# A change to a kernel

A Trainium2 kernel in Tile. Each change is traced through the code before it is run; then its result is given, and at the end why.

## The inputs

From the reference program:

~~~python
D_MODEL = 1024
BATCH = 1
SEQ = 1024
DEPTH = 2
CTX_LEN = 256
GRID_W = 64
EPS = 1e-6
FOURIER_GROUPS = 4
FOURIER_GD = 64
FOURIER_W = FOURIER_GROUPS * FOURIER_GD
ATT_HEADS = 8
ATT_KV_HEADS = 2
ATT_GROUP = ATT_HEADS // ATT_KV_HEADS
HEAD_DIM = 64
ATT_W = ATT_HEADS * HEAD_DIM
ATT_KV_W = ATT_KV_HEADS * HEAD_DIM
HG_HEADS = 4
HG_DK = 64
HG_DV = 64
HG_W = HG_HEADS * HG_DK
MIX_W = FOURIER_W + ATT_W + HG_W
OFF_FOURIER = 0
OFF_Q = OFF_FOURIER + FOURIER_W
OFF_K = OFF_Q + ATT_W
OFF_V = OFF_K + ATT_KV_W
OFF_FF = OFF_V + ATT_KV_W
OFF_FB = OFF_FF + HG_W
OFF_I = OFF_FB + HG_W
OFF_HQ = OFF_I + HG_W
OFF_G = OFF_HQ + HG_W
PROJ_W = OFF_G + HG_W
D_FF = -(-8 * D_MODEL // (3 * 256)) * 256
ROPE_THETA = 10000.0
Q_BLOCK = 128
HG_CHUNK = 64
kernel_name = "hybrid_fourier_gqa_hgrn2_dit_prefix"
_drawn_inputs = setup_inputs
def setup_inputs(seed: int = 0) -> dict:
    key = jax.random.key(seed)
    ks = jax.random.split(key, 18)
    nrm = jax.random.normal
    f32 = jnp.float32
    return {
        "x": nrm(ks[0], (BATCH, SEQ, D_MODEL), f32),
        "c": nrm(ks[1], (BATCH, D_MODEL), f32),
        "ctx": nrm(ks[2], (BATCH, CTX_LEN, D_MODEL), f32),
        "c_ctx": nrm(ks[3], (D_MODEL,), f32),
        "w_ada": nrm(ks[4], (DEPTH, D_MODEL, 6 * D_MODEL), f32) * D_MODEL ** -0.5,
        "b_ada": nrm(ks[5], (DEPTH, 6 * D_MODEL), f32) * 0.02,
        "w_in": nrm(ks[6], (DEPTH, D_MODEL, PROJ_W), f32) * D_MODEL ** -0.5,
        "w_four": nrm(ks[7], (DEPTH, FOURIER_W, FOURIER_W), f32) * FOURIER_W ** -0.5,
        "q_norm": 1.0 + 0.02 * nrm(ks[8], (DEPTH, HEAD_DIM), f32),
        "k_norm": 1.0 + 0.02 * nrm(ks[9], (DEPTH, HEAD_DIM), f32),
        "hg_lb_logits": 0.5 * nrm(ks[10], (2, DEPTH, HG_W), f32),
        "hg_norm": 1.0 + 0.02 * nrm(ks[11], (DEPTH, HG_DV), f32),
        "w_out": nrm(ks[12], (DEPTH, MIX_W, D_MODEL), f32) * MIX_W ** -0.5,
        "w_gate": nrm(ks[13], (DEPTH, D_MODEL, D_FF), f32) * D_MODEL ** -0.5,
        "w_up": nrm(ks[14], (DEPTH, D_MODEL, D_FF), f32) * D_MODEL ** -0.5,
        "w_down": nrm(ks[15], (DEPTH, D_FF, D_MODEL), f32) * D_FF ** -0.5,
        "final_norm": 1.0 + 0.02 * nrm(ks[16], (D_MODEL,), f32),
    }
def setup_inputs(seed=0):
    import zlib
    import numpy as np
    out = dict(_drawn_inputs(seed))
    spreads = {}
    factors = {'ctx': 3.187, 'q_norm': 8.0, 'k_norm': 8.0, 'hg_norm': 8.0, 'final_norm': 2.841}
    for name, (base, spread) in spreads.items():
        noise = np.random.default_rng([zlib.crc32(name.encode()), seed]).standard_normal(out[name].shape)
        drawn = base * np.exp(spread * noise) if base else spread * noise
        out[name] = __import__('jax').numpy.asarray(drawn.astype(out[name].dtype))
    for name, factor in factors.items():
        out[name] = (out[name] * factor).astype(out[name].dtype)
    return out
~~~

## The kernel

This version passes the check below. Parts that the changes do not touch are left out, as marked.

~~~python
import itertools
from contextlib import ExitStack
import numpy as np
import concourse.bass as bass
import concourse.tile as tile
from concourse import mybir
from concourse._compat import with_exitstack
F32 = mybir.dt.float32
F32R = mybir.dt.float32r
U8 = mybir.dt.uint8
AF = mybir.ActivationFunctionType
ALU = mybir.AluOpType
AX = mybir.AxisListType
PSUM = bass.MemoryType.PSUM
P = 128
D = 1024
KD = 8
S = 1024
CTX = 256
T = S + CTX
DEPTH = 2
DFF = 2816
NFF = DFF // P
EPS = 1e-6
OFF_Q, OFF_K, OFF_V, OFF_FF, OFF_FB, OFF_I, OFF_HQ, OFF_G = 256, 768, 896, 1024, 1280, 1536, 1792, 2048
LEVELS = (32, 16, 8, 4, 2, 1)
MASK = {m: i for i, m in enumerate(LEVELS)}
# ... lines 28 to 67 left out
    for mm in LEVELS:
# ... lines 69 to 72 left out
RAWB = 2
WB = 2
WAB = 2
TB = 5
PAB = 6
ACB = 4
QAB = 8
PSB = {"mm": 2, "sc": 2, "mx": 2, "pv": 2}
AHEAD = 2
DELAY = 2
ORDER = (2, 3, 4, 6, 7, 0, 1, 5)
RATE = 1.2
CHUNKS = ((0, 256), (256, 512), (768, 512))
class Kern:
    def __init__(self, ctx, tc, I, C, out, dbg=None, stop=99):
        self.tc, self.nc, self.I, self.C, self.out = tc, tc.nc, I, C, out
        self.dbg = dbg or {}
        self.stop = stop
        E = ctx.enter_context
        self.cst = E(tc.tile_pool(name="cst", bufs=1))
        self.s5 = E(tc.tile_pool(name="s5", bufs=NS5))
        self.wp = E(tc.tile_pool(name="wp", bufs=3))
        self.tp = E(tc.tile_pool(name="tp", bufs=3))
        self.sp = E(tc.tile_pool(name="sp", bufs=4))
        self.pp = E(tc.tile_pool(name="pp", bufs=2, space=PSUM))
        self.dr = E(tc.tile_pool(name="dr", bufs=1, space=bass.MemoryType.DRAM))
        self.n = 0
    def five(self, name, dt=F32, shape=(P, T)):
        return self.s5.tile(list(shape), dt, tag="s5", name=name)
    def t2(self, name, dt=F32, tag="t2", bufs=TB):
        return self.tp.tile([P, 512], dt, tag=tag, name=name, bufs=bufs)
    def ps(self, tag, name, shape=(P, 512), dt=F32):
        return self.pp.tile(list(shape), dt, tag=tag, name=name, bufs=PSB[tag])
    def split(self, src, hi, lo):
        self.nc.scalar.copy(out=hi, in_=src)
        self.nc.vector.tensor_tensor(out=lo, in0=src, in1=hi, op=ALU.subtract)
    def mm3(self, out, terms):
        n = len(terms)
        for i, (lh, ll, rh, rl) in enumerate(terms):
            self.nc.tensor.matmul(out, lh, rh, start=(i == 0), stop=False)
            self.nc.tensor.matmul(out, lh, rl, start=False, stop=False)
            self.nc.tensor.matmul(out, ll, rh, start=False, stop=(i == n - 1))
    def dump(self, name, ap):
        if name in self.dbg:
            self.nc.sync.dma_start(out=self.dbg[name], in_=ap)
    def exp_ln_set(self, after=None):
        nc = self.nc
        load = mybir.InstLoadActFuncSet(name=nc.get_next_instruction_name(), engine=mybir.EngineType.Activation,
                                        act_func_set_id=6, ins=[], outs=[])
        with self.tc.issue_after(after) if after is not None else ExitStack():
            nc.scalar.add_instruction(load)
        return load
    def consts(self):
        nc, C, I = self.nc, self.C, self.I
# ... lines 127 to 130 left out
        self.c["ident"] = self.cst.tile([P, P], F32, name="c_ident")
# ... lines 132 to 134 left out
        nc.tensor.transpose(ptr[:, 0:16], cv, self.c["ident"][0:16, 0:16])
        sc32 = self.cst.tile([P, KD, 32], F32, name="sc32")
# ... lines 137 to 139 left out
        ones = self.cst.tile([P, P], F32, name="ones")
        nc.vector.memset(ones, 1.0)
        self.c["ones"] = ones
        eps = self.cst.tile([P, 1], F32, name="eps")
        nc.vector.memset(eps, EPS)
        self.eps = eps
    def vectors(self):
        nc, C, I = self.nc, self.C, self.I
        rows = self.t2("rows")[:, 0:P]
        nc.vector.memset(rows, 0.0)
        nc.sync.dma_start(out=rows[24:120], in_=I["b_ada"].rearrange("l (m p) -> (l m) p", p=P))
        nc.sync.dma_start(out=rows[16:24], in_=I["hg_lb_logits"].rearrange("a b (j p) -> (a b j) p", p=P))
        for i, nm in enumerate(("q_norm", "k_norm", "hg_norm")):
            for h in range(2):
                nc.sync.dma_start(out=rows[120 + 2 * i:122 + 2 * i, 64 * h:64 * h + 64], in_=I[nm])
        ptr = self.ps("mx", "ptr")
        nc.tensor.transpose(ptr[:, 0:P], rows, self.c["ident"])
        colv = self.cst.tile([P, P], F32, name="colv")
        nc.vector.tensor_copy(out=colv, in_=ptr[:, 0:P])
        self.colv = colv
        self.c["blk"] = self.cst.tile([P, P], F32, name="c_blk")
        nc.sync.dma_start(out=self.c["blk"], in_=C["blk"])
        self.c["masks"] = self.cst.tile([P, 6, 64], U8, name="c_masks")
        mi = self.t2("mi", mybir.dt.int32)[:, 0:384].rearrange("p (a b) -> p a b", b=64)
        nc.sync.dma_start(out=mi, in_=C["masks"])
        nc.vector.tensor_copy(out=self.c["masks"], in_=mi)
    def lower_bounds(self):
        nc = self.nc
        lg = self.colv[:, 16:24].rearrange("p (a b j) -> p a b j", a=2, b=2)
        self.lb = self.cst.tile([P, 2, 2], F32, name="lb")
        self.om = self.cst.tile([P, 2, 2], F32, name="om")
        self.lnom = self.cst.tile([P, 2, 2], F32, name="lnom")
        mxv = self.cst.tile([P, 2, 2], F32, name="lbmx")
        e = self.cst.tile([P, 2, 2, 2], F32, name="lbe")
        z = self.cst.tile([P, 2, 2, 2], F32, name="lbz")
        sm = self.cst.tile([P, 2, 2], F32, name="lbs")
        v = nc.vector
        v.tensor_tensor(out=mxv, in0=lg[:, :, 0], in1=lg[:, :, 1], op=ALU.max)
        for b in range(2):
            v.tensor_tensor(out=z[:, :, b], in0=lg[:, :, b], in1=mxv, op=ALU.subtract)
        nc.scalar.activation(out=e, in_=z, func=AF.Exp)
        v.tensor_tensor(out=sm, in0=e[:, :, 0], in1=e[:, :, 1], op=ALU.add)
        v.reciprocal(out=mxv, in_=sm)
        v.tensor_tensor(out=self.lb, in0=e[:, :, 1], in1=mxv, op=ALU.mult)
        v.tensor_tensor(out=self.om, in0=e[:, :, 0], in1=mxv, op=ALU.mult)
        nc.scalar.activation(out=sm, in_=sm, func=AF.Ln)
        v.tensor_tensor(out=self.lnom, in0=z[:, :, 0], in1=sm, op=ALU.subtract)
    def gain(self, nm, l):
        r = {"q_norm": 120, "k_norm": 122, "hg_norm": 124}[nm] + l
        return self.colv[:, r:r + 1]
    def ada(self, l, thirds=(0, 1, 2), tags=("wa",)):
        nc = self.nc
        if thirds[0] == 0:
            self.mod[l] = self.cst.tile([P, 6, KD, 2], F32, name=f"mod{l}")
        tag = itertools.cycle(tags)
        for a in thirds:
            acc = self.ps("pv", f"ada{l}_{a}")
            for k in range(KD):
                for q in range(4):
                    t = next(tag)
                    w = self.t2(f"wa{l}_{a}_{k}_{q}", tag=t, bufs={"wa": WAB, "pa": PAB, "acc": ACB}[t])
                    c0 = a * 2048 + q * 512
                    nc.sync.dma_start(out=w, in_=self.I["w_ada"][l, k * P:(k + 1) * P, c0:c0 + 512])
                    nc.tensor.matmul(acc[32 * q:32 * q + 32], self.sc32[:, k, :], w, start=(k == 0), stop=(k == KD - 1))
                yield
            rowsb = self.t2(f"adar{l}_{a}")
            nc.scalar.copy(out=rowsb, in_=acc)
            pt = self.ps("mx", f"adat{l}_{a}")
            for b in range(4):
                nc.tensor.transpose(pt[:, b * P:(b + 1) * P], rowsb[:, b * P:(b + 1) * P], self.c["ident"])
            src = pt.rearrange("p (b q r) -> p q b r", b=4, q=4)
            dst = self.mod[l].rearrange("p v (hh b) s -> p (v hh) b s", b=4)[:, 4 * a:4 * a + 4]
            bia = self.colv[:, 24 + 48 * l + 16 * a:24 + 48 * l + 16 * a + 16].rearrange("p (q b) -> p q b", b=4)
            for s in range(2):
                nc.vector.tensor_tensor(out=dst[:, :, :, s], in0=src[:, :, :, s], in1=bia, op=ALU.add)
            for vec in (1, 4):
                lo, hi = 2 * a, 2 * a + 2
                if lo <= vec < hi:
                    nc.vector.tensor_scalar(out=self.mod[l][:, vec], in0=self.mod[l][:, vec], scalar1=1.0, scalar2=None, op0=ALU.add)
            yield
    def rstd(self, ss, n, width, name):
        r = self.t2(name, tag="t2", bufs=TB)
        self.nc.scalar.activation(out=r[:, :n], in_=ss[:, :n], func=AF.Ln, scale=1.0 / width, bias=self.eps)
        self.nc.scalar.activation(out=r[:, :n], in_=r[:, :n], func=AF.Exp, scale=-0.5)
        return r
    def modulate(self, src, r, d, s, l, vsc, vsh, hi, lo):
        nc = self.nc
        n = src.shape[-1]
        sc, sh = self.mod[l][:, vsc, d, s:s + 1], self.mod[l][:, vsh, d, s:s + 1]
        u = self.t2("hf")[:, :n]
        nc.vector.scalar_tensor_tensor(out=u, in0=src, scalar=sc, in1=r, op0=ALU.mult, op1=ALU.mult)
        if d % 2:
            nc.scalar.activation(out=u, in_=u, func=AF.Identity, bias=sh)
            nc.scalar.copy(out=hi, in_=u)
            nc.gpsimd.tensor_tensor(out=lo, in0=u, in1=hi, op=ALU.subtract)
        else:
            nc.scalar.activation(out=hi, in_=u, func=AF.Identity, bias=sh)
            nc.vector.scalar_tensor_tensor(out=lo, in0=u, scalar=sh, in1=hi, op0=ALU.add, op1=ALU.subtract)
    def new_h(self, tag):
        self.hh = [self.five(f"{tag}hh{d}", F32R) for d in range(KD)]
        self.hl = [self.five(f"{tag}hl{d}", F32R) for d in range(KD)]
    def first_chunk(self, ci):
        nc, I = self.nc, self.I
        c0, n = CHUNKS[ci]
        xs = []
        for t in range(n // P):
            tok = c0 + t * P
            src = I["ctx"][0, tok:tok + P] if ci == 0 else I["x"][0, tok - CTX:tok - CTX + P]
            if ci < 2:
                xt = self.wp.tile([P, D], F32, tag=("raw", "wh", "wl")[tok // P % 3], name=f"xt{tok}", bufs=2)
                nc.sync.dma_start(out=xt, in_=src)
                xs.append([xt[:, 0:512], xt[:, 512:D]])
            else:
                xs.append([self.t2(f"xt{tok}{b}", tag="qa", bufs=QAB) for b in range(2)])
                for b in range(2):
                    nc.sync.dma_start(out=xs[-1][b], in_=src[:, b * 512:(b + 1) * 512])
        yield
        R = self.ps(("sc", "sc", "mx")[ci], f"fr{ci}")
        for t, xt in enumerate(xs):
            ss = self.sp.tile([P, 2], F32, name="fss")
            for b in range(2):
                nc.scalar.activation(out=self.t2("junk"), in_=xt[b], func=AF.Square, accum_out=ss[:, b:b + 1])
            r = self.sp.tile([P, 1], F32, name="fr")
            nc.vector.tensor_tensor(out=r, in0=ss[:, 0:1], in1=ss[:, 1:2], op=ALU.add)
            nc.scalar.activation(out=r, in_=r, func=AF.Ln, scale=1.0 / D, bias=self.eps)
            nc.scalar.activation(out=r, in_=r, func=AF.Exp, scale=-0.5)
            rb = self.t2("rb")[:, 0:P]
            nc.vector.tensor_scalar(out=rb, in0=self.c["ones"], scalar1=r, scalar2=None, op0=ALU.mult)
            nc.tensor.matmul(R[:, t * P:(t + 1) * P], rb, self.c["ident"])
        for d in range(KD):
            pt = self.ps("mm", f"xtp{ci}_{d}")
            for t, xt in enumerate(xs):
                nc.tensor.transpose(pt[:, t * P:(t + 1) * P], xt[d // 4][:, d % 4 * P:d % 4 * P + P], self.c["ident"])
            if d % 2:
                nc.scalar.copy(out=self.xT[d][:, c0:c0 + n], in_=pt[:, :n])
            else:
                nc.vector.tensor_copy(out=self.xT[d][:, c0:c0 + n], in_=pt[:, :n])
        nc.vector.tensor_copy(out=self.R[:, c0:c0 + n], in_=R[:, :n])
        yield
    def squares(self, acc, d, ci):
        nc = self.nc
        c0, n = CHUNKS[ci]
        x = self.xT[d][:, c0:c0 + n]
        if d == 0:
            nc.scalar.activation(out=acc[:, :n], in_=x, func=AF.Square)
            return
        sq = self.t2("sq")[:, :n]
        nc.scalar.activation(out=sq, in_=x, func=AF.Square)
        (nc.vector if d % 2 else nc.gpsimd).tensor_tensor(out=acc[:, :n], in0=acc[:, :n], in1=sq, op=ALU.add)
    def square_acc(self, ci):
        return self.t2(f"sqa{ci}", tag="acc", bufs=ACB)
    def square_sum(self, acc, ci):
        n = CHUNKS[ci][1]
        ss = self.ps("pv", f"ss{ci}")
        self.nc.tensor.matmul(ss[:, :n], self.c["ones"], acc[:, :n])
        return ss
    def norm_chunk(self, tag, l, vsc, vsh, ci, ss):
        self.modulate_chunk(l, vsc, vsh, ci, self.rstd(ss, CHUNKS[ci][1], D, f"{tag}r{ci}"))
    def modulate_chunk(self, l, vsc, vsh, ci, r):
        c0, n = CHUNKS[ci]
        for d in range(KD):
            cs = slice(c0, c0 + n)
            self.modulate(self.xT[d][:, cs], r[:, :n], d, 1 if ci == 0 else 0, l, vsc, vsh, self.hh[d][:, cs], self.hl[d][:, cs])
    def slab(self, src, name, width=P):
        nc = self.nc
        raw = self.wp.tile([P, KD, width], F32, tag="raw", name="r" + name, bufs=RAWB)
        nc.sync.dma_start(out=raw, in_=src)
        hi = self.wp.tile([P, KD, width], F32R, tag="wh", name="h" + name, bufs=WB)
        lo = self.wp.tile([P, KD, width], F32R, tag="wl", name="l" + name, bufs=WB)
        self.split(raw, hi, lo)
        return hi, lo
    def proj_slab(self, l, c0):
        return self.slab(self.I["w_in"][l, :, c0:c0 + P].rearrange("(k p) c -> p k c", p=P), f"win{l}_{c0}")
    def proj_chunk(self, l, c0, slab, ci, consume):
        hi, lo = slab
        t0, n = CHUNKS[ci]
        acc = self.ps("mm", f"u{l}_{c0}_{ci}")
        self.mm3(acc[:, :n], [(hi[:, k], lo[:, k], self.hh[k][:, t0:t0 + n], self.hl[k][:, t0:t0 + n]) for k in range(KD)])
        consume(ci, t0, n, acc[:, :n])
    def proj(self, l, c0, chunks, consume):
        slab = self.proj_slab(l, c0)
        for ci in chunks:
            self.proj_chunk(l, c0, slab, ci, consume)
    def qk_norm_rope(self, l, nm, ci, t0, n, acc, dst):
        nc = self.nc
        g = self.gain(nm, l)
        q = self.t2("qraw")
        nc.scalar.copy(out=q[:, :n], in_=acc)
        sq = self.t2("qsq")
        nc.scalar.activation(out=sq[:, :n], in_=acc, func=AF.Square)
        ss = self.ps("mx", "qss")
        nc.tensor.matmul(ss[:, :n], self.c["blk"], sq[:, :n])
        r = self.rstd(ss, n, 64, "qr")
        if ci == 0:
            nc.vector.scalar_tensor_tensor(out=dst, in0=q[:, :n], scalar=g, in1=r[:, :n], op0=ALU.mult, op1=ALU.mult)
            return
        x0 = t0 - CTX
        rot = self.ps("mx", "qrot")
        nc.tensor.matmul(rot[:, :n], self.permg[nm], q[:, :n])
        nc.vector.tensor_tensor(out=sq[:, :n], in0=rot[:, :n], in1=self.sin[:, x0:x0 + n], op=ALU.mult)
        nc.vector.scalar_tensor_tensor(out=q[:, :n], in0=q[:, :n], scalar=g, in1=self.cos[:, x0:x0 + n], op0=ALU.mult, op1=ALU.mult)
        nc.vector.tensor_tensor(out=q[:, :n], in0=q[:, :n], in1=sq[:, :n], op=ALU.add)
        nc.vector.tensor_tensor(out=dst, in0=q[:, :n], in1=r[:, :n], op=ALU.mult)
    def attention_setup(self, l):
        nc = self.nc
        self.cos = self.five(f"cos{l}", shape=(P, S))
        self.sin = self.five(f"sin{l}", shape=(P, S))
        nc.sync.dma_start(out=self.cos, in_=self.C["cos"])
        nc.sync.dma_start(out=self.sin, in_=self.C["sin"])
        self.permg = {}
        for nm in ("q_norm", "k_norm"):
            self.permg[nm] = self.sp.tile([P, P], F32, tag="pg" + nm, name=f"pg{nm}{l}", bufs=1)
            nc.sync.dma_start(out=self.permg[nm], in_=self.C["perm"])
            nc.vector.tensor_scalar(out=self.permg[nm], in0=self.permg[nm], scalar1=self.gain(nm, l), scalar2=None, op0=ALU.mult)
    def keys(self, l):
        nc = self.nc
# ... lines 356 to 359 left out
        def consume(ci, t0, n, acc):
            k = self.t2("kro")[:, :n]
            self.qk_norm_rope(l, "k_norm", ci, t0, n, acc, k)
            for g in range(2):
                own = slice(64 * g, 64 * g + 64)
                oth = slice(64 - 64 * g, P - 64 * g)
                nc.scalar.copy(out=self.K1[g][own, t0:t0 + n], in_=k[own])
                nc.vector.tensor_tensor(out=self.K1[g][oth, t0:t0 + n], in0=k[own], in1=self.K1[g][own, t0:t0 + n], op=ALU.subtract)
                nc.scalar.copy(out=self.K2[g][0:64, t0:t0 + n], in_=k[own])
        self.proj(l, OFF_K, (0, 1, 2), consume)
    def value_weights(self, l):
        nc = self.nc
        W = 384
        src = self.I["w_in"][l].rearrange("(k p) c -> p k c", p=P)
        wh = [self.t2(f"wvh{l}_{k}", F32R, tag="qa", bufs=QAB)[:, 0:W] for k in range(KD)]
        wl = [self.t2(f"wvl{l}_{k}", F32R, tag=("pa", "acc")[k // 6], bufs=(PAB, ACB)[k // 6])[:, 0:W] for k in range(KD)]
        for k in range(KD):
            raw = self.wp.tile([P, W], F32, tag="raw", name=f"rv{l}_{k}", bufs=RAWB)
            nc.sync.dma_start(out=raw[:, 0:P], in_=src[:, k, OFF_V:OFF_V + P])
            nc.sync.dma_start(out=raw[:, P:W], in_=src[:, k, OFF_I:OFF_I + 256])
            self.split(raw, wh[k], wl[k])
        self.wv = wh, wl
    def values(self, l):
        nc = self.nc
        W = 384
        wh, wl = self.wv
        if True:
            self.V = self.five(f"V{l}", shape=(P, 10, P))
        for t in range(10):
            acc = self.ps("mm", f"v{l}_{t}")
            ts = slice(t * P, (t + 1) * P)
            self.mm3(acc[:, :W], [(self.hh[k][:, ts], self.hl[k][:, ts], wh[k], wl[k]) for k in range(KD)])
            nc.scalar.copy(out=self.V[:, t], in_=acc[:, 0:P])
            vi = self.t2("vi")
            nc.vector.tensor_copy(out=vi[:, 0:256], in_=acc[:, P:W])
            nc.sync.dma_start(out=self.dv[t], in_=vi[:, 0:256])
    def queries(self, l, j):
        nc = self.nc
        def consume(ci, t0, n, acc):
            q = self.t2("qro")[:, :n]
            self.qk_norm_rope(l, "q_norm", ci, t0, n, acc, q)
            nc.sync.dma_start(out=self.dq[j][:, t0:t0 + n], in_=q)
        self.proj(l, OFF_Q + j * P, (0, 1, 2) if l == 0 else (1, 2), consume)
    def unit_prepare(self, l, i, j, ci, ops):
        nc = self.nc
        t0, n = CHUNKS[ci]
        g = j // 2
        q = self.t2("qf")[:, :n]
        nc.sync.dma_start(out=q, in_=self.dq[j][:, t0:t0 + n])
        if i == 0 or i % 2:
            Q1, Q2 = [[self.t2(f"Q{x}{a}", F32R, tag="qa", bufs=QAB)[:, :n] for a in range(2)] for x in range(2)]
        else:
            Q1, Q2 = [[t[:, a, :n] for a in range(2)] for t in
                      [self.wp.tile([P, 2, 512], F32R, tag=tag, name="Q" + tag, bufs=WB) for tag in ("wh", "wl")]]
# ... lines 414 to 422 left out
        mp = self.sp.tile([P, 8, 3], F32, tag="mp", name="mp", bufs=3)
# ... lines 424 to 431 left out
        if len(ranges) > 1:
            m = self.sp.tile([P, 8], F32, tag="m", name="m", bufs=3)
            nc.vector.tensor_reduce(out=m, in_=mp, axis=AX.X, op=ALU.max)
        pt = self.ps("mx", "mt")
        nc.tensor.transpose(pt[:2 * nt, 0:P], m, self.c["ident"])
        mh = self.sp.tile([8, 2, P], F32R, tag="mh", name="mh", bufs=2)
# ... lines 438 to 448 left out
        acc = [self.t2(f"acc{a}", tag="acc", bufs=ACB)[:, :n] for a in range(2)]
        add = [nc.gpsimd.tensor_tensor, nc.gpsimd.tensor_tensor]
        ps = []
# ... lines 452 to 456 left out
                    sc = self.ps("sc", "sc")
# ... lines 458 to 478 left out
    def unit_finish(self, j, ci, pv, acc):
        nc = self.nc
        n = CHUNKS[ci][1]
        sm = self.ps("mx", "sm")
        for a in range(2):
            nc.tensor.matmul(sm[64 * a:64 * a + 64, :n], self.c["ones"][:, 0:64], acc[a])
        r = self.t2("ar")[:, :n]
        nc.scalar.activation(out=r, in_=sm[:, :n], func=AF.Ln)
        nc.scalar.activation(out=r, in_=r, func=AF.Exp, scale=-1.0)
        nc.vector.tensor_tensor(out=r, in0=pv[:, :n], in1=r, op=ALU.mult)
        nc.sync.dma_start(out=self.dmix[2 + j, :, CHUNKS[ci][0]:CHUNKS[ci][0] + n], in_=r)
    def simple_out(self, idx):
        def consume(ci, t0, n, acc):
            u = self.t2("uo")
            self.nc.scalar.copy(out=u[:, :n], in_=acc)
            self.nc.sync.dma_start(out=self.du[idx][:, t0:t0 + n], in_=u[:, :n])
        return consume
    def log_sigmoid(self, acc, n):
        nc = self.nc
        a = self.t2("lsa")[:, :n]
        nc.scalar.activation(out=a, in_=acc, func=AF.Abs)
        nc.scalar.activation(out=a, in_=a, func=AF.Exp, scale=-1.0)
        nc.scalar.activation(out=a, in_=a, func=AF.Ln, bias=self.c["ones"][:, 0:1])
        nc.vector.scalar_tensor_tensor(out=a, in0=acc, scalar=0.0, in1=a, op0=ALU.min, op1=ALU.subtract)
        return a
    def gate_out(self, l, dr, j):
        nc = self.nc
        v = nc.vector
        def consume(ci, t0, n, acc):
            lf = self.log_sigmoid(acc, n)
            k = self.t2("gk")[:, :n]
            if l == 0:
                v.tensor_tensor(out=k, in0=lf, in1=acc, op=ALU.subtract)
            else:
                v.scalar_tensor_tensor(out=k, in0=lf, scalar=self.lnom[:, dr, j:j + 1], in1=acc, op0=ALU.add, op1=ALU.subtract)
            nc.scalar.activation(out=lf, in_=lf, func=AF.Exp)
            nc.scalar.activation(out=k, in_=k, func=AF.Exp)
            if l:
                v.tensor_scalar(out=lf, in0=lf, scalar1=self.om[:, dr, j:j + 1], scalar2=self.lb[:, dr, j:j + 1], op0=ALU.mult, op1=ALU.add)
            for nm, t in (("f", lf), ("k", k)):
                nc.sync.dma_start(out=self.dg[nm, dr, j][:, t0:t0 + n], in_=t)
        return consume
    def silu_out(self, j):
        nc = self.nc
        def consume(ci, t0, n, acc):
            lf = self.log_sigmoid(acc, n)
            nc.scalar.activation(out=lf, in_=lf, func=AF.Exp)
            nc.vector.tensor_tensor(out=lf, in0=acc, in1=lf, op=ALU.mult)
            nc.sync.dma_start(out=self.dsg[j][:, t0:t0 + n], in_=lf)
        return consume
    def hgrn(self, l, j):
# ... lines 530 to 533 left out
        hs = [slice(0, 64), slice(64, P)]
        def load(src, name, a=0):
            t = self.five(f"{name}{l}_{j}")
            nc.sync.dma_start(out=t[:, a:], in_=src[:, a:])
            return t
        V = [load(self.dg["k", dr, j], f"hk{dr}") for dr in range(2)]
# ... lines 540 to 543 left out
        W = {ci: self.five(f"W{l}_{j}{ci}", shape=(P, 2, CHUNKS[ci][1])) for ci in cis}
        at = {ci: self.five(f"at{l}_{j}{ci}", shape=(P, nbk[ci], P)) for ci in cis}
        for ci in cis:
            nc.gpsimd.memset(Vm[ci], 0.0)
        yield
        for ci in cis:
# ... lines 550 to 553 left out
            lp = self.ps("mm", "lp").rearrange("p (b t) -> p b t", t=64)
# ... lines 555 to 560 left out
        GG = [self.five(f"G{dr}{l}_{j}") for dr in range(2)]
        G = [x for x in f]
# ... lines 563 to 565 left out
        while m < P:
# ... lines 567 to 584 left out
                lp = self.ps("mm", "lp").rearrange("p (b t) -> p b t", t=64)
# ... lines 586 to 616 left out
            G = G2
# ... lines 618 to 623 left out
        for ci in cis:
# ... lines 625 to 628 left out
        ST = [self.five(f"ST{l}_{j}_{dr}", shape=(P, 10, P)) for dr in range(2)]
        for dr in range(2):
# ... lines 631 to 635 left out
                pt = self.ps("mm", "kdt").rearrange("p (c e) -> p c e", e=P)
                for x, c in enumerate(cc):
                    nc.tensor.transpose(pt[:, x], V[dr][:, c * P:(c + 1) * P], self.c["ident"])
                nc.scalar.copy(out=kt[:, i:i + len(cc)], in_=pt[:, :len(cc)])
                kv = self.ps("mm", "kv").rearrange("p (c e) -> p c e", e=P)
# ... lines 641 to 647 left out
        for ci in (0, 1, 2) if l == 0 else (1, 2):
            a, n = CHUNKS[ci]
            o = self.ps("mm", "ho")
# ... lines 651 to 661 left out
            ss = self.ps("mm", "oss")
# ... lines 663 to 668 left out
    def fourier(self, l):
# ... lines 670 to 673 left out
        AB = [[ABs[p][:, i] for p in range(2)] for i in range(2)]
# ... lines 675 to 679 left out
            pa = self.ps("mm", "pab")
# ... lines 681 to 685 left out
        U = []
# ... lines 687 to 693 left out
        for f in range(2):
            hi, lo = [], []
            for kt in range(2):
                raw = self.wp.tile([P, 4, 256], F32, tag="raw", name=f"dft{l}{f}{kt}", bufs=RAWB)
                nc.sync.dma_start(out=raw, in_=self.C["dft"][f, :, kt])
                hi.append(self.five(f"dfth{l}{f}{kt}", F32R, (P, 4, 256)))
                lo.append(self.five(f"dftl{l}{f}{kt}", F32R, (P, 4, 256)))
                self.split(raw, hi[kt], lo[kt])
            dft += [hi, lo]
        yield
        def pq(tok):
            acc = self.ps("mm", "pq")
            ts = slice(tok, tok + P)
            self.mm3(acc, [(U[i][0][:, ts], U[i][1][:, ts], AB[i][0], AB[i][1]) for i in range(2)])
            return acc
        def transform(Y, k2, scale, put):
            for ch in range(2):
                acc = self.ps("mm", "fo")
                terms = []
                for f in range(2):
                    cs = slice(f * 256 + ch * P, f * 256 + ch * P + P)
                    for kt in range(2):
                        terms.append((Y[kt][0][:, cs], Y[kt][1][:, cs], dft[2 * f][kt][:, k2], dft[2 * f + 1][kt][:, k2]))
                self.mm3(acc[:, 0:256], terms)
                put(ch, acc[:, 0:256], scale)
        if l == 0:
# ... lines 720 to 722 left out
            Y = [(Yh[:, kt], Yl[:, kt]) for kt in range(2)]
            def put(ch, acc, scale):
                o = self.t2("fco")
                nc.scalar.activation(out=o[:, 0:256], in_=acc, func=AF.Copy, scale=scale)
                nc.sync.dma_start(out=self.dmix[ch, :, 0:CTX], in_=o[:, 0:256])
            transform(Y, 0, 1.0 / 128, put)
            yield
        R = [[], [], [], []]
        for kt in range(2):
            za, zb, dd = two("za"), two("zb"), two("zd")
            for b in range(4):
                nc.scalar.copy(out=(za if b < 2 else zb)[:, b % 2], in_=pq(CTX + b * 256 + kt * P))
            v.tensor_tensor(out=dd, in0=za, in1=zb, op=ALU.subtract)
            v.tensor_tensor(out=za, in0=za, in1=zb, op=ALU.add)
# ... lines 737 to 740 left out
            A, B = slice(0, 256), slice(256, 512)
# ... lines 742 to 745 left out
            for par, y in ((0, even), (1, odd)):
                h, lo = two(f"yh{par}", F32R), two(f"yl{par}", F32R)
                self.split(y, h, lo)
                for i in range(2):
                    R[par + 2 * i].append((h[:, i], lo[:, i]))
            yield
        O = [self.five(f"fo{l}{ch}", shape=(P, 256, 4)) for ch in range(2)]
        def put(k2):
            def f(ch, acc, scale):
                nc.scalar.activation(out=O[ch][:, :, k2], in_=acc, func=AF.Copy, scale=scale)
            return f
        for k2 in range(4):
            transform(R[k2], k2, 1.0 / 256, put(k2))
            yield
        for ch in range(2):
            nc.sync.dma_start(out=self.dmix[ch, :, CTX:], in_=O[ch].rearrange("p a b -> p (a b)"))
    def out_proj(self, l):
        nc = self.nc
        chunks = (0, 1, 2) if l == 0 else (1, 2)
        t0 = 0 if l == 0 else CTX
        mh = [self.five(f"mh{l}_{k}", F32R) for k in range(KD)]
        ml = [self.five(f"ml{l}_{k}", F32R) for k in range(KD)]
        ss = {ci: self.square_acc(ci) for ci in chunks}
        self.xT = []
        def load():
            d = len(self.xT)
            self.xT.append(self.five(f"xT{l}_{d}"))
            nc.sync.dma_start(out=self.xT[d][:, t0:], in_=self.dx[l][d][:, t0:])
        for ci in chunks:
            for k in ORDER:
                c0, n = CHUNKS[ci]
                m = self.t2("mixf")
                nc.sync.dma_start(out=m[:, :n], in_=self.dmix[k, :, c0:c0 + n])
                self.split(m[:, :n], mh[k][:, c0:c0 + n], ml[k][:, c0:c0 + n])
            if ci < 2:
                load()
        for d in range(KD):
            if d >= len(self.xT):
                load()
            hi, lo = self.slab(self.I["w_out"][l, :, d * P:(d + 1) * P].rearrange("(k p) c -> p k c", p=P), f"wo{l}_{d}")
            for ci in chunks:
                c0, n = CHUNKS[ci]
                acc = self.ps("mm", "oacc")
                self.mm3(acc[:, :n], [(hi[:, k], lo[:, k], mh[k][:, c0:c0 + n], ml[k][:, c0:c0 + n]) for k in ORDER])
                self.add_residual(l, 2, d, ci, acc)
                self.squares(ss[ci], d, ci)
        return ss
    def add_residual(self, l, vec, d, ci, acc):
        c0, n = CHUNKS[ci]
        s = 1 if ci == 0 else 0
        x = self.xT[d][:, c0:c0 + n]
        self.nc.vector.scalar_tensor_tensor(out=x, in0=acc[:, :n], scalar=self.mod[l][:, vec, d, s:s + 1], in1=x, op0=ALU.mult, op1=ALU.add)
    def ffn(self, l, bg, after):
        nc = self.nc
        I = self.I
        chunks = (0, 1, 2) if l == 0 else (1, 2)
        for g in range(NFF // 2):
            A = {}
            for i in range(2):
                f0 = (2 * g + i) * P
                gh, gl = self.slab(I["w_gate"][l, :, f0:f0 + P].rearrange("(k p) c -> p k c", p=P), f"wg{l}_{f0}")
                uh, ul = self.slab(I["w_up"][l, :, f0:f0 + P].rearrange("(k p) c -> p k c", p=P), f"wu{l}_{f0}")
                for ci in chunks:
                    c0, n = CHUNKS[ci]
                    cs = slice(c0, c0 + n)
                    pg, pu = self.ps("mm", "pg"), self.ps("sc", "pu")
                    self.mm3(pg[:, :n], [(gh[:, k], gl[:, k], self.hh[k][:, cs], self.hl[k][:, cs]) for k in range(KD)])
                    self.mm3(pu[:, :n], [(uh[:, k], ul[:, k], self.hh[k][:, cs], self.hl[k][:, cs]) for k in range(KD)])
                    sg = self.t2("sg")
                    self.last_silu = nc.scalar.activation(out=sg[:, :n], in_=pg[:, :n], func=AF.Silu).ins
                    nc.vector.tensor_tensor(out=sg[:, :n], in0=pu[:, :n], in1=sg[:, :n], op=ALU.mult)
                    tag, bufs = (("qa", QAB), ("pa", PAB))[i]
                    A[i, ci] = [self.t2(f"a{p}", F32R, tag=tag, bufs=bufs)[:, :n] for p in "hl"]
                    self.split(sg[:, :n], *A[i, ci])
                    next(bg, None)
            dn = []
            for i in range(2):
                f0 = (2 * g + i) * P
                dn.append(self.slab(I["w_down"][l, f0:f0 + P, :].rearrange("p (k c) -> p k c", c=P), f"wd{l}_{f0}"))
            last = g == NFF // 2 - 1
            if last:
                self.load = load = self.exp_ln_set(self.last_silu)
            def down(ci, d):
                acc = self.ps("mx", "fd")
                n = CHUNKS[ci][1]
                self.mm3(acc[:, :n], [(dn[i][0][:, d], dn[i][1][:, d], *A[i, ci]) for i in range(2)])
                self.add_residual(l, 5, d, ci, acc)
            if not last:
                for d in range(KD):
                    for ci in chunks:
                        down(ci, d)
                continue
            for ci in chunks:
                ss = self.square_acc(ci) if l + 1 < DEPTH else None
                for d in range(KD):
                    down(ci, d)
                    if ss is not None:
                        self.squares(ss, d, ci)
                with self.tc.issue_after(load):
                    after(ci, ss)
    def final(self, ci):
        nc = self.nc
        if ci == 1:
            self.gf = [self.t2(f"gf{b}", tag="acc", bufs=ACB) for b in range(2)]
            for b in range(2):
                nc.sync.dma_start(out=self.gf[b], in_=self.I["final_norm"][b * 512:(b + 1) * 512].rearrange("(o d) -> o d", o=1).to_broadcast([P, 512]))
        gf = self.gf
        for t in range(4 * ci - 4, 4 * ci):
            xt = self.wp.tile([P, D], F32, tag="raw", name=f"xo{t}", bufs=RAWB)
            ss = self.sp.tile([P, 2], F32, name="oss2")
            for b in range(2):
                pt = self.ps("mm", "xop")
                for d in range(4):
                    nc.tensor.transpose(pt[:, d * P:(d + 1) * P], self.xT[4 * b + d][:, CTX + t * P:CTX + (t + 1) * P], self.c["ident"])
                nc.scalar.activation(out=xt[:, b * 512:(b + 1) * 512], in_=pt, func=AF.Square, accum_out=ss[:, b:b + 1])
                nc.vector.tensor_copy(out=xt[:, b * 512:(b + 1) * 512], in_=pt)
            r = self.sp.tile([P, 1], F32, name="orr")
            nc.vector.tensor_tensor(out=r, in0=ss[:, 0:1], in1=ss[:, 1:2], op=ALU.add)
            nc.scalar.activation(out=r, in_=r, func=AF.Ln, scale=1.0 / D, bias=self.eps)
            nc.scalar.activation(out=r, in_=r, func=AF.Exp, scale=-0.5)
            for b in range(2):
                xb = xt[:, b * 512:(b + 1) * 512]
                nc.vector.scalar_tensor_tensor(out=xb, in0=xb, scalar=r, in1=gf[b], op0=ALU.mult, op1=ALU.mult)
            nc.sync.dma_start(out=self.out[0, t * P:(t + 1) * P, :], in_=xt)
    def run(self):
        nc = self.nc
        self.mod = {}
        self.dq = [self.dr.tile([P, T], F32, name=f"dq{i}") for i in range(4)]
        self.dv = self.dr.tile([10, P, 256], F32, name="dv")
        self.du = [self.dr.tile([P, T], F32, name=f"du{i}") for i in range(4)]
        self.dsg = [self.dr.tile([P, T], F32, name=f"dsg{i}") for i in range(2)]
        self.dg = {(nm, dr, j): self.dr.tile([P, T], F32, name=f"d{nm}{dr}{j}") for nm in "fk" for dr in range(2) for j in range(2)}
        self.dmix = self.dr.tile([KD, P, T], F32, name="dmix")
        self.dx = [[self.dr.tile([P, T], F32, name=f"dx{l}_{i}") for i in range(KD)] for l in range(DEPTH)]
        self.consts()
        self.load = self.exp_ln_set(self.last_silu)
        with self.tc.issue_after(self.load):
            self.new_h("a0")
            self.xT = [self.five(f"x0T{d}") for d in range(KD)]
            self.R = self.five("R")
            first = [self.first_chunk(ci) for ci in range(3)]
            for f in first:
                next(f)
            self.vectors()
            for f in first:
                next(f)
            early = [self.proj_slab(0, c0) for c0 in (0, P)]
            for _ in self.ada(0, (0,), ("pa",) * PAB + ("acc",) * ACB + ("wa",) * WAB):
                pass
            for ci in range(3):
                c0, n = CHUNKS[ci]
                self.modulate_chunk(0, 1, 0, ci, self.R[:, c0:c0 + n])
                for i in range(2):
                    self.proj_chunk(0, i * P, early[i], ci, self.simple_out(i))
            for d in range(KD):
                nc.sync.dma_start(out=self.dx[0][d], in_=self.xT[d])
            self.lower_bounds()
        for l in range(DEPTH):
            with self.tc.issue_after(self.load):
                self.mixers(l)
            if self.stop <= 1 + 2 * l:
                return
            bg = self.ada(1) if l == 0 else iter(())
            def after(ci, ss):
                if l + 1 == DEPTH:
                    self.final(ci)
                    return
                c0, n = CHUNKS[ci]
                if ci == 0:
                    for _ in bg:
                        pass
                    self.new_h("a1")
                self.norm_chunk("a1", 1, 1, 0, ci, self.square_sum(ss, ci))
                if ci:
                    for d in range(KD):
                        nc.sync.dma_start(out=self.dx[1][d][:, c0:c0 + n], in_=self.xT[d][:, c0:c0 + n])
            self.ffn(l, bg, after)
            if "x2_%d" % l in self.dbg:
                for d in range(KD):
                    nc.sync.dma_start(out=self.dbg["x2_%d" % l][d][:, CTX * l:], in_=self.xT[d][:, CTX * l:])
            if self.stop <= 2 + 2 * l:
                return
    def mixers(self, l):
        nc = self.nc
        full = (0, 1, 2)
        part = (0, 1, 2) if l == 0 else (1, 2)
        bg = self.ada(0, (1, 2)) if l == 0 else iter(())
        step = lambda k=1: [next(bg, None) for _ in range(k)]
        if l:
            for i in range(2):
                self.proj(l, i * P, part, self.simple_out(i))
        self.proj(l, OFF_HQ, part, self.simple_out(2))
        self.proj(l, OFF_G, part, self.silu_out(0))
        self.value_weights(l)
        self.values(l)
# ... lines 941 to 950 left out
        def prepare(i):
            if i < len(units):
                ops[i] = []
                return self.unit_prepare(l, i, *units[i], ops[i])
            return iter(())
        for i in range(AHEAD):
            for _ in prepare(i):
                pass
        for j in range(2):
            for dr in range(2):
                self.proj(l, (OFF_FF, OFF_FB)[dr] + j * P, full, self.gate_out(l, dr, j))
                step(2)
            if j:
                self.proj(l, OFF_HQ + j * P, part, self.simple_out(2 + j))
                self.proj(l, OFF_G + j * P, part, self.silu_out(j))
        step(99)
        other = itertools.chain(self.hgrn(l, 0), self.hgrn(l, 1), self.fourier(l))
        credit = 0.0
        self.pending = None
        for i, u in enumerate(units):
            ahead = prepare(i + AHEAD)
            for _ in self.unit_attend(l, *u, *ops.pop(i)):
                next(ahead, None)
                credit += RATE
                while credit >= 1:
                    next(other, None)
                    credit -= 1
            for _ in ahead:
                pass
        self.pending()
        for _ in other:
            pass
        ss = self.out_proj(l)
        for d in range(KD):
            if ("x1_%d" % l) in self.dbg:
                nc.sync.dma_start(out=self.dbg["x1_%d" % l][d][:, CTX * l:], in_=self.xT[d][:, CTX * l:])
        if "mix%d" % l in self.dbg:
            nc.sync.dma_start(out=self.dbg["mix%d" % l], in_=self.dmix)
        if self.stop <= 1 + 2 * l:
            return
        self.new_h(f"f{l}")
        for ci in part:
            self.norm_chunk(f"f{l}", l, 4, 3, ci, self.square_sum(ss[ci], ci))
@with_exitstack
def build(ctx: ExitStack, tc: tile.TileContext, I, C, out, dbg=None, stop=99):
    Kern(ctx, tc, I, C, out, dbg, stop).run()
_INS = ["x", "c", "ctx", "c_ctx", "w_ada", "b_ada", "w_in", "w_four", "q_norm", "k_norm",
        "hg_lb_logits", "hg_norm", "w_out", "w_gate", "w_up", "w_down", "final_norm"]
def kernel(**inputs):
    import concourse.bacc as bacc
    from concourse.bass_utils import run_bass_kernel_spmd
    nc = bacc.Bacc("TRN2", target_bir_lowering=False, num_devices=1)
    arrays, I, C = {}, {}, {}
    for name in _INS:
        a = np.ascontiguousarray(inputs[name])
        arrays[f"in_{name}_dram"] = a
        I[name] = nc.dram_tensor(f"in_{name}_dram", a.shape, mybir.dt.from_np(a.dtype), kind="ExternalInput").ap()
    for name, a in _constants().items():
        arrays[f"const_{name}_dram"] = a
        C[name] = nc.dram_tensor(f"const_{name}_dram", a.shape, mybir.dt.from_np(a.dtype), kind="ExternalInput").ap()
    out = nc.dram_tensor("out_0_dram", (1, S, D), F32, kind="ExternalOutput").ap()
    with tile.TileContext(nc) as tc:
        build(tc, I, C, out)
    r = run_bass_kernel_spmd(nc, [arrays], core_ids=[0])
    return r.results[0]["out_0_dram"]
~~~

## The check

Each version is built for the chip and then run in the instruction-level simulator with its race detector on. The run must end, and the outputs must be finite and agree with the reference within bounds. A version can fail by a data race, a semaphore race, a deadlock, NaN or inf, wrong values, a read of memory that it has not written, or a refusal by the build. The simulator fills memory that was never written with NaN and refuses most reads of bytes that still belong to an earlier tile. Tile gives a tile its slot at its first write; tiles of one tag take their slots in the order in which the code first writes them, while other ready work may be reordered; a deadlock over slots is found when the kernel is built.

## Change 1, to the kernel above

~~~diff
--- before.py
+++ after.py
@@ -316,6 +316,15 @@
         acc = self.ps("mm", f"u{l}_{c0}_{ci}")
         self.mm3(acc[:, :n], [(hi[:, k], lo[:, k], self.hh[k][:, t0:t0 + n], self.hl[k][:, t0:t0 + n]) for k in range(KD)])
         consume(ci, t0, n, acc[:, :n])
+    def early_slabs(self, l):
+        if l == 0:
+            self.early = [(i * P, self.simple_out(i)) for i in range(2)]
+        else:
+            self.early = [((OFF_FF, OFF_FB)[dr], self.gate_out(l, dr, 0)) for dr in range(2)]
+        self.early = [(c0, self.proj_slab(l, c0), out) for c0, out in self.early]
+    def early_chunk(self, l, ci):
+        for c0, slab, out in self.early:
+            self.proj_chunk(l, c0, slab, ci, out)
     def proj(self, l, c0, chunks, consume):
         slab = self.proj_slab(l, c0)
         for ci in chunks:
@@ -779,19 +788,32 @@
                 self.split(m[:, :n], mh[k][:, c0:c0 + n], ml[k][:, c0:c0 + n])
             if ci < 2:
                 load()
-        for d in range(KD):
+        slabs = {}
+        def slab(d):
             if d >= len(self.xT):
                 load()
-            hi, lo = self.slab(self.I["w_out"][l, :, d * P:(d + 1) * P].rearrange("(k p) c -> p k c", p=P), f"wo{l}_{d}")
+            slabs[d] = self.slab(self.I["w_out"][l, :, d * P:(d + 1) * P].rearrange("(k p) c -> p k c", p=P), f"wo{l}_{d}")
+        def block(d, ci):
+            c0, n = CHUNKS[ci]
+            hi, lo = slabs[d]
+            acc = self.ps("mm", "oacc")
+            self.mm3(acc[:, :n], [(hi[:, k], lo[:, k], mh[k][:, c0:c0 + n], ml[k][:, c0:c0 + n]) for k in ORDER])
+            self.add_residual(l, 2, d, ci, acc)
+            self.squares(ss[ci], d, ci)
+        for d in range(KD - 2):
+            slab(d)
             for ci in chunks:
-                c0, n = CHUNKS[ci]
-                acc = self.ps("mm", "oacc")
-                self.mm3(acc[:, :n], [(hi[:, k], lo[:, k], mh[k][:, c0:c0 + n], ml[k][:, c0:c0 + n]) for k in ORDER])
-                self.add_residual(l, 2, d, ci, acc)
-                self.squares(ss[ci], d, ci)
-        return ss
-    def add_residual(self, l, vec, d, ci, acc):
-        c0, n = CHUNKS[ci]
+                block(d, ci)
+        slab(KD - 2)
+        slab(KD - 1)
+        self.hh, self.hl = mh, ml
+        for ci in chunks:
+            block(KD - 2, ci)
+            block(KD - 1, ci)
+            self.norm_chunk(f"f{l}", l, 4, 3, ci, self.square_sum(ss[ci], ci))
+    def add_residual(self, l, vec, d, ci, acc, o=0, n=None):
+        c0 = CHUNKS[ci][0] + o
+        n = n or CHUNKS[ci][1]
         s = 1 if ci == 0 else 0
         x = self.xT[d][:, c0:c0 + n]
         self.nc.vector.scalar_tensor_tensor(out=x, in0=acc[:, :n], scalar=self.mod[l][:, vec, d, s:s + 1], in1=x, op0=ALU.mult, op1=ALU.add)
@@ -825,48 +847,56 @@
             last = g == NFF // 2 - 1
             if last:
                 self.load = load = self.exp_ln_set(self.last_silu)
-            def down(ci, d):
+            def down(ci, d, o=0, n=None):
+                n = n or CHUNKS[ci][1]
                 acc = self.ps("mx", "fd")
-                n = CHUNKS[ci][1]
-                self.mm3(acc[:, :n], [(dn[i][0][:, d], dn[i][1][:, d], *A[i, ci]) for i in range(2)])
-                self.add_residual(l, 5, d, ci, acc)
+                self.mm3(acc[:, :n], [(dn[i][0][:, d], dn[i][1][:, d], *[x[:, o:o + n] for x in A[i, ci]]) for i in range(2)])
+                self.add_residual(l, 5, d, ci, acc, o, n)
             if not last:
                 for d in range(KD):
                     for ci in chunks:
                         down(ci, d)
-                continue
-            for ci in chunks:
-                ss = self.square_acc(ci) if l + 1 < DEPTH else None
-                for d in range(KD):
-                    down(ci, d)
-                    if ss is not None:
-                        self.squares(ss, d, ci)
+            elif l + 1 < DEPTH:
+                ss = {}
+                for ci in chunks:
+                    ss[ci] = self.square_acc(ci)
+                    for d in range(KD):
+                        down(ci, d)
+                        self.squares(ss[ci], d, ci)
+                    if ci == 2:
+                        self.early_slabs(l + 1)
+                    if ci:
+                        with self.tc.issue_after(load):
+                            after(ci - 1, ss[ci - 1])
                 with self.tc.issue_after(load):
-                    after(ci, ss)
-    def final(self, ci):
-        nc = self.nc
-        if ci == 1:
+                    after(2, ss[2])
+            else:
+                for ci, o, n in ((1, 0, 512), (2, 0, 256), (2, 256, 256)):
+                    for d in range(KD):
+                        down(ci, d, o, n)
+                    with self.tc.issue_after(load):
+                        self.final(CHUNKS[ci][0] + o, n)
+    def final(self, c0, n):
+        nc = self.nc
+        if c0 == CTX:
             self.gf = [self.t2(f"gf{b}", tag="acc", bufs=ACB) for b in range(2)]
             for b in range(2):
                 nc.sync.dma_start(out=self.gf[b], in_=self.I["final_norm"][b * 512:(b + 1) * 512].rearrange("(o d) -> o d", o=1).to_broadcast([P, 512]))
-        gf = self.gf
-        for t in range(4 * ci - 4, 4 * ci):
-            xt = self.wp.tile([P, D], F32, tag="raw", name=f"xo{t}", bufs=RAWB)
+        for t in range(c0 // P, (c0 + n) // P):
             ss = self.sp.tile([P, 2], F32, name="oss2")
-            for b in range(2):
-                pt = self.ps("mm", "xop")
+            pts = [self.ps(tag, "xop") for tag in ("mm", "sc")]
+            for b, pt in enumerate(pts):
                 for d in range(4):
-                    nc.tensor.transpose(pt[:, d * P:(d + 1) * P], self.xT[4 * b + d][:, CTX + t * P:CTX + (t + 1) * P], self.c["ident"])
-                nc.scalar.activation(out=xt[:, b * 512:(b + 1) * 512], in_=pt, func=AF.Square, accum_out=ss[:, b:b + 1])
-                nc.vector.tensor_copy(out=xt[:, b * 512:(b + 1) * 512], in_=pt)
+                    nc.tensor.transpose(pt[:, d * P:(d + 1) * P], self.xT[4 * b + d][:, t * P:(t + 1) * P], self.c["ident"])
+                nc.scalar.activation(out=self.t2("junk"), in_=pt, func=AF.Square, accum_out=ss[:, b:b + 1])
             r = self.sp.tile([P, 1], F32, name="orr")
             nc.vector.tensor_tensor(out=r, in0=ss[:, 0:1], in1=ss[:, 1:2], op=ALU.add)
             nc.scalar.activation(out=r, in_=r, func=AF.Ln, scale=1.0 / D, bias=self.eps)
             nc.scalar.activation(out=r, in_=r, func=AF.Exp, scale=-0.5)
-            for b in range(2):
-                xb = xt[:, b * 512:(b + 1) * 512]
-                nc.vector.scalar_tensor_tensor(out=xb, in0=xb, scalar=r, in1=gf[b], op0=ALU.mult, op1=ALU.mult)
-            nc.sync.dma_start(out=self.out[0, t * P:(t + 1) * P, :], in_=xt)
+            for b, pt in enumerate(pts):
+                xb = self.t2("xo")
+                nc.vector.scalar_tensor_tensor(out=xb, in0=pt, scalar=r, in1=self.gf[b], op0=ALU.mult, op1=ALU.mult)
+                nc.sync.dma_start(out=self.out[0, t * P - CTX:(t + 1) * P - CTX, b * 512:(b + 1) * 512], in_=xb)
     def run(self):
         nc = self.nc
         self.mod = {}
@@ -889,42 +919,31 @@
             self.vectors()
             for f in first:
                 next(f)
-            early = [self.proj_slab(0, c0) for c0 in (0, P)]
+            self.early_slabs(0)
             for _ in self.ada(0, (0,), ("pa",) * PAB + ("acc",) * ACB + ("wa",) * WAB):
                 pass
             for ci in range(3):
                 c0, n = CHUNKS[ci]
                 self.modulate_chunk(0, 1, 0, ci, self.R[:, c0:c0 + n])
-                for i in range(2):
-                    self.proj_chunk(0, i * P, early[i], ci, self.simple_out(i))
+                self.early_chunk(0, ci)
             for d in range(KD):
                 nc.sync.dma_start(out=self.dx[0][d], in_=self.xT[d])
             self.lower_bounds()
         for l in range(DEPTH):
             with self.tc.issue_after(self.load):
                 self.mixers(l)
-            if self.stop <= 1 + 2 * l:
-                return
             bg = self.ada(1) if l == 0 else iter(())
             def after(ci, ss):
-                if l + 1 == DEPTH:
-                    self.final(ci)
-                    return
                 c0, n = CHUNKS[ci]
                 if ci == 0:
                     for _ in bg:
                         pass
-                    self.new_h("a1")
                 self.norm_chunk("a1", 1, 1, 0, ci, self.square_sum(ss, ci))
+                self.early_chunk(1, ci)
                 if ci:
                     for d in range(KD):
                         nc.sync.dma_start(out=self.dx[1][d][:, c0:c0 + n], in_=self.xT[d][:, c0:c0 + n])
             self.ffn(l, bg, after)
-            if "x2_%d" % l in self.dbg:
-                for d in range(KD):
-                    nc.sync.dma_start(out=self.dbg["x2_%d" % l][d][:, CTX * l:], in_=self.xT[d][:, CTX * l:])
-            if self.stop <= 2 + 2 * l:
-                return
     def mixers(self, l):
         nc = self.nc
         full = (0, 1, 2)
@@ -958,7 +977,8 @@
                 pass
         for j in range(2):
             for dr in range(2):
-                self.proj(l, (OFF_FF, OFF_FB)[dr] + j * P, full, self.gate_out(l, dr, j))
+                if l == 0 or j:
+                    self.proj(l, (OFF_FF, OFF_FB)[dr] + j * P, full, self.gate_out(l, dr, j))
                 step(2)
             if j:
                 self.proj(l, OFF_HQ + j * P, part, self.simple_out(2 + j))
@@ -980,17 +1000,7 @@
         self.pending()
         for _ in other:
             pass
-        ss = self.out_proj(l)
-        for d in range(KD):
-            if ("x1_%d" % l) in self.dbg:
-                nc.sync.dma_start(out=self.dbg["x1_%d" % l][d][:, CTX * l:], in_=self.xT[d][:, CTX * l:])
-        if "mix%d" % l in self.dbg:
-            nc.sync.dma_start(out=self.dbg["mix%d" % l], in_=self.dmix)
-        if self.stop <= 1 + 2 * l:
-            return
-        self.new_h(f"f{l}")
-        for ci in part:
-            self.norm_chunk(f"f{l}", l, 4, 3, ci, self.square_sum(ss[ci], ci))
+        self.out_proj(l)
 @with_exitstack
 def build(ctx: ExitStack, tc: tile.TileContext, I, C, out, dbg=None, stop=99):
     Kern(ctx, tc, I, C, out, dbg, stop).run()
~~~

### Trace

1. Hunks in order.
   - `early_slabs` / `early_chunk`: new methods keeping slabs in `self.early`; tags `raw`, `wh`, `wl`, and PSUM `mm` through `proj_chunk`.
   - `out_proj`: `slab(d)` and `block(d, ci)` split; d = 6 and 7 run together per chunk; `self.hh, self.hl = mh, ml`; the norm is moved inside.
   - `add_residual`, `down`: an offset `o` and a width `n`.
   - `ffn` tail: at layer 0 `after` lags by one chunk and `early_slabs(l + 1)` is called at `ci == 2`; at layer 1 the chunks are (1,0,512), (2,0,256), (2,256,256).
   - `final`: takes `c0, n`; reads PSUM tiles of `mm` and `sc` twice; output goes through `t2` tiles.
   - `run`, `mixers`: early calls, `new_h("a1")` and `new_h("f..")` removed, two gate projections skipped at layer 1, debug code removed.

2. `early_slabs(0)` in `run`. It builds `[(0, simple_out(0)), (128, simple_out(1))]`, then calls `proj_slab(0, 0)` and `proj_slab(0, 128)`. Each `slab` makes one `wh` and one `wl` tile with `bufs=WB`, WB = 2. Both slots of each tag are therefore taken by these two slabs. The loop in `run` uses them for ci 0, 1, 2 through `self.early_chunk(0, ci)`. This is the same use as the removed local `early`, except that the list now stays on the object.

3. `out_proj`, aliasing. Does the norm overwrite mix data still to be read? At layer 0, d = 0..5 run all three chunks first. Then for ci = 0 `block(6, 0)` and `block(7, 0)` read `mh[k][:, 0:256]`, and only then does `norm_chunk` write `hh[d][:, 0:256]`, the same columns. For ci = 1 the columns are 256:768, for ci = 2 768:1280. The reads of a column range all precede its overwrite in the code, and Tile tracks the write-after-read. `ss[ci]` is complete, since `squares` has run for d = 0..7. At layer 1 only columns 256 on are written and read. The aliasing is closed.

4. Slots in `out_proj`. `slab(6)` and `slab(7)` fill two `wh` and two `wl` slots; the earlier slabs' last readers are traced before them. `acc` holds three square tiles at layer 0 out of ACB = 4. Nothing inside the tail asks for a third `wh`, so this part makes no cycle by itself.

5. `ffn` tail at layer 1. `down(2, d, 256, 256)` slices `A[i, ci]` at 256:512 and adds into xT from 768 + 256 = 1024, width 256. `final(1024, 256)` gives t = 8, 9 and output rows 768..1023. `final(256, 512)` gives t = 2..5, rows 0..511; `final(768, 256)` t = 6, 7. The rows are covered once. In the residual, `s` is 0 for ci 1 and 2, as required.

6. `final`, operands. `scalar_tensor_tensor` has `in0=pt` in PSUM and `in1=self.gf[b]` in SBUF, so only one tensor input is in PSUM, within the limit the Trainium skill's PSUM page sets for VectorE. The Square on ScalarE and the later VectorE read of `pt` are ordered by `r`, which depends on `ss`. `gf` is made when `c0 == CTX`, the first call. Each `t` takes one `mm` and one `sc` tile of two. Closed.

7. `ffn` tail at layer 0, run by hand; `chunks` is (0, 1, 2).
   - ci = 0: `ss[0]`, eight `down`, no `after`.
   - ci = 1: `ss[1]`, eight `down`; `if ci == 2` is false; `if ci:` is true, so `after(0, ss[0])` runs.
   - ci = 2: `down`, then `self.early_slabs(1)`, then `after(1, ss[1])`; after the loop `after(2, ss[2])`.
   
   Question: what does `self.early` hold when `after(0, ss[0])` calls `self.early_chunk(1, 0)`? The only assignments are in `early_slabs`, and the only earlier call is `self.early_slabs(0)`. The call with 1 comes one trip later. So the list still holds the two layer-0 slabs, with `simple_out(0)` and `simple_out(1)`.

8. Consequence for values. `proj_chunk(1, 0, slab, 0, simple_out(0))` would multiply layer 1's h by layer 0's w_in columns and write `du[0]` columns 0:256. The `gate_out` results of layer 1 for chunk 0 and j = 0 are never made, since `mixers` now skips them under `if l == 0 or j`. `dg["k", dr, 0]` and `dg["f", dr, 0]` columns 0:256 would keep layer 0's data, and `hgrn` loads the former in a printed line. Values alone would be wrong, if the run got that far.

9. Consequence for slots. Those matmuls are new accessors of the tiles `hwin0_0`, `lwin0_0`, `hwin0_128`, `lwin0_128`. A tile's release depends on all its accessors, so none of the four can be freed before the matmuls at the end of layer 0's ffn. From step 2 they occupy both `wh` and both `wl` slots.

10. Who needs a slot in between? `mixers(0)` starts with `self.proj(l, OFF_HQ, part, self.simple_out(2))`, whose `slab` makes the third `wh` tile after `xt` use has ended. Its first write, `nc.scalar.copy(out=hi, in_=src)`, waits for the release of an early slab. That release waits for the matmuls of `early_chunk(1, 0)`. They read `self.hh` columns 0:256 as written by `norm_chunk("a1", ...)`, which needs xT after all `down` calls, which need the `w_down` slabs: later `wh` tiles of the same tag. First writes within one tag keep code order, so those slabs cannot go ahead of the OFF_HQ one.
    The cycle is: OFF_HQ slab, release of the early slab, `early_chunk(1, 0)`, norm of layer 1, `w_down` slabs, OFF_HQ slab. No reordering breaks it, as both slots of the tag are held.

11. Could the `xt` tiles of `first_chunk` leave a spare slot? Those of chunks 0 and 1 share `raw`, `wh`, `wl` with `bufs=2`; they add users before the early slabs but no slot. The count of two stands.

12. Remaining: the `early_slabs(1)` slabs, made after all `down` reads of `dn`, are last used in `after(2)`, before layer 1's `mixers`; that is sound. Parts of `mixers`, `hgrn` and `unit_prepare` are left out, but the printed OFF_HQ projection is enough for the cycle.

13. Weighing: the stale `self.early` list at `after(0, ...)` would give wrong values, but its accesses keep all `wh` and `wl` slots from layer 0's start to the end of its ffn. The scheduler meets this first and on every schedule, so the build should report a deadlock over slots before any number is computed.

Verdict before the run: it deadlocks (chance of passing: 2 in 100).

### Result

The version deadlocked.

~~~text
DeadlockException: Deadlock detected!
Tile rv0_0_1086 (needed by I-1087, InstDMACopy from kernel.py::387) is waiting for a slot of tag 'raw' of pool 'wp' (bufs=2); all of that tag's slots are held by rwin0_1792_875, rwin0_2048_965.
Tile hwin0_1792_877 (needed by I-879, InstTensorCopy from kernel.py::107) is waiting for a slot of tag 'wh' of pool 'wp' (bufs=2); all of that tag's slots are held by hwin0_0_456, hwin0_128_462.
Tile pgq_norm1_15348 (needed by I-15349, InstDMACopy from kernel.py::361) is waiting for a slot of tag 'pgq_norm' of pool 'sp' (bufs=1); all of that tag's slots are held by pgq_norm0_1446.
Tile pgk_norm1_15351 (needed by I-15352, InstDMACopy from kernel.py::361) is waiting for a slot of tag 'pgk_norm' of pool 'sp' (bufs=1); all of that tag's slots are held by pgk_norm0_1449.
Tile wa1_0_0_2_7800 (needed by I-7801, InstDMACopy from kernel.py::202) is waiting for a slot of tag 'wa' of pool 'tp' (bufs=2); all of that tag's slots are held by wa1_0_0_0_7794, wa1_0_0_1_7797.
If the tiles on a line above must be live at the same time, raise bufs= for their tag or give some of them another tag.
  line 1022, in kernel: with tile.TileContext(nc) as tc:
~~~

## Trying a fix

Steps 7 to 10 found it: `after(0, ss[0])` uses the stale `self.early`. In the message, `hwin0_1792_877` (OFF_HQ) lacks a `wh` slot, both held by `hwin0_0_456` and `hwin0_128_462`; `rwin0_1792_875` and `rwin0_2048_965` then block `rv0_0_1086` in `raw`.

~~~diff
--- before.py
+++ after.py
@@ -940,5 +940,6 @@
                         pass
                 self.norm_chunk("a1", 1, 1, 0, ci, self.square_sum(ss, ci))
-                self.early_chunk(1, ci)
+                for c in ((), (0, 1), (2,))[ci]:
+                    self.early_chunk(1, c)
                 if ci:
                     for d in range(KD):
~~~

Chunk 0 is still normalised early, but its gate projections now follow `early_slabs(1)`, so the layer-0 slabs end in `run` and all three chunks get layer-1 weights. Both `wh` slots come free after the last `down`, traced before the new slabs. No tile is added. The remaining risk is a second fault in the rewritten `out_proj` or `final`, or a cycle through left-out lines; the printed accesses show none. Chance of passing: 88 in 100.

The patched version passed the check.

The run confirms that the slot cycle is gone and that the outputs agree with the reference; the patched version was not run on a chip. The patch cures the fault: chunk 0 is now projected with layer 1's slabs. It gives up the place of chunk 0's early projections ahead of the last `down` calls, and they also follow chunk 1's norm in the code, which the fault did not require. The printed lines show no second place to mend.

## Why change 1 failed

`early_chunk` multiplies whatever `self.early` holds, so its refill has to precede every use meant for the new layer. Tile's rule is that a tile's release depends on all its accessors, and a late use of an old slab is one of them. Before the change `early` was a local list, used up in `run`, and each layer 1 gate projection took its slab from `proj` just ahead of its chunks.

The trace in hindsight. The forecast before the first run was right. Steps 7, 9 and 10 decided it: the stale list, the late readers, the OFF_HQ slab as the one refused a `wh` slot.

Step 10 says "after all `down` calls"; the norm of chunk 0 needs those of chunk 0 alone, and the cycle is the same.

The wrong values of step 8 were never computed, since the build stopped first. The patched version does not have them, because its `early_chunk(1, c)` calls all come after `early_slabs(1)`. Step 8 also leans on `hgrn`, only partly printed, and step 12 leaves parts of `mixers` and `unit_prepare` open; the verdict rests on neither.

To carry over. When a name that holds tiles is refilled, check that the refill precedes every use meant for the new tiles, above all where a consumer lags in a loop; a stale use keeps the old tiles' slots held until that late reader.
